# A change to a kernel

A Trainium2 kernel in raw Bass. Each change is traced through the code before it is run; then its result is given, and at the end why.

## The inputs

From the reference program:

~~~python
D_MODEL = 1024
BATCH = 1
SEQ = 512
DEPTH = 2
N_A = DEPTH // 2
N_B = DEPTH - N_A
N_VRES = max(N_A - 1, 0)
HEAD_DIM = 64
N_HEADS = D_MODEL // HEAD_DIM
D_FF = 4 * D_MODEL
DECAY_LORA = 64
AAA_LORA = 64
MV_LORA = 32
GATE_LORA = 160
Q_BLOCK = 128
N_MOD = 6
NORM_EPS = 1e-6
GN_EPS = 64e-5
L2_EPS = 1e-12
CTX_LEN = 256
GRID_W = 64
N_MIXERS = 2
EXPAND = 2
D_INNER = EXPAND * D_MODEL
MLSTM_HEADS = 4
MLSTM_HEAD_DIM = D_INNER // MLSTM_HEADS
CHUNK = 64
CONV_K = 3
FOURIER_GROUPS = 8
FOURIER_GROUP_DIM = D_INNER // FOURIER_GROUPS
N_MLSTM_LAYERS = (DEPTH + 1) // 2
N_FOURIER_LAYERS = DEPTH // 2
LAST_MLSTM = ((DEPTH - 1) // N_MIXERS) * N_MIXERS
EPS = 1e-6
H = MLSTM_HEADS
DH = MLSTM_HEAD_DIM
_drawn_inputs = setup_inputs
def setup_inputs(seed=0):
    out = dict(first_inputs(seed))
    for name, value in second_inputs(seed + 1).items():
        if name != "x":
            out[name + "_2"] = value
    return out
def setup_inputs(seed=0):
    import zlib
    import numpy as np
    out = dict(_drawn_inputs(seed))
    spreads = {}
    factors = {'rw_w1': 8.0,
     'rw_w2': 8.0,
     'rw_kk': 3.925,
     'rw_ka': 3.745,
     'rw_lnw': 4.175,
     'rw_lnb': 6.234,
     'kv_norm_g': 8.0,
     'kv_mod_b': 8.0,
     'kv_kg': 8.0,
     'fx_qg': 8.0,
     'm_conv_b_2': 2.97,
     'm_b_i_2': 8.0}
    for name, (base, spread) in spreads.items():
        noise = np.random.default_rng([zlib.crc32(name.encode()), seed]).standard_normal(out[name].shape)
        drawn = base * np.exp(spread * noise) if base else spread * noise
        out[name] = __import__('jax').numpy.asarray(drawn.astype(out[name].dtype))
    for name, factor in factors.items():
        out[name] = (out[name] * factor).astype(out[name].dtype)
    return out
~~~

## The kernel

This version passes the check below. Parts that the changes do not touch are left out, as marked.

~~~python
from contextlib import ExitStack
import numpy as np
import concourse.bass as bass
from concourse import mybir
F32 = mybir.dt.float32
F32R = mybir.dt.float32r
ACT = mybir.ActivationFunctionType
ALU = mybir.AluOpType
AX = mybir.AxisListType
ds = bass.ds
P = 128
T = 512
D = 1024
KT = D // P
# ... lines 15 to 19 left out
CH = 64
# ... lines 21 to 23 left out
RAW, SPL = 2, 2
NACC = 4
# ... lines 26 to 32 left out
def blocks(w, width=256, kt=8):
    w = np.asarray(w)
    rows, n = w.shape
# ... lines 36 to 44 left out
def stream(x):
    def mlp(i):
        up, down = x["mlp_up"][i], x["mlp_down"][i]
# ... lines 48 to 76 left out
    for h in range(4):
        c, after = slice(512 * h, 512 * (h + 1)), slice(512 * (h + 1), 512 * (h + 2))
        gate = np.zeros((1, P, 12, P), wif.dtype)
        for t in range(3):
            for d in range(2):
                part = wif[d, t, c].reshape(4, P, 8).transpose(1, 0, 2)
# ... lines 83 to 102 left out
def vectors(x):
# ... lines 104 to 116 left out
    v["kg"], v["qg"] = cols(np.tile(x["kv_kg"], 2)), cols(np.tile(x["fx_qg"][0], 2))
# ... lines 118 to 121 left out
    bias = np.zeros((P, 1), np.float32)
    for d in range(2):
        bias[64 * d:64 * d + 4, 0] = x["m_b_i_2"][0, d]
        bias[64 * d + 32:64 * d + 36, 0] = x["m_b_f_2"][0, d]
    v["bif"] = bias
# ... lines 127 to 129 left out
def constants():
    c = {}
    i = np.arange(P)
    same = i[:, None] // 64 == i[None] // 64
    c["ident"] = np.eye(P)
    c["ones"] = np.ones((P, P))
    c["head"] = same * 1.0
    t = np.arange(CH)
    c["mrec"] = np.concatenate([i[:, None] % CH < t[None], i[:, None] % CH <= t[None]], 1)
    c["eye"] = i[:, None] % CH == t[None]
# ... lines 140 to 145 stand in the diff
    c["zero"] = np.zeros((P, 1))
    c["epsg"] = np.full((P, 1), GN_EPS)
    return {k: np.asarray(v, np.float32) for k, v in c.items()}
def folded_channels():
    order = [np.concatenate([np.arange(P), [P], np.arange(2 * P - 1, P, -1)]) + 2 * P * g for g in range(ET // 2)]
    return np.concatenate(order)
def dft_tables():
    a = 2 * np.pi * (np.arange(256)[:, None] * np.arange(P + 1)[None] % 256) / 256
    sin = np.sin(a[:, :P])
    ch = np.concatenate([np.cos(a), sin], 1).reshape(2, P, HC).transpose(1, 0, 2)
    b = 2 * np.pi * (np.arange(T)[:, None] * np.arange(HC)[None] % T) / T
# ... lines 157 to 161 left out
def layout(x):
# ... lines 163 to 165 left out
    arrays = {
        "wst": np.concatenate([b for _, _, b in seq]),
        "vec": np.concatenate(list(vec.values()), 1),
        "con": np.concatenate(list(con.values()), 1),
# ... lines 170 to 180 left out
        at = 0
# ... lines 182 to 185 left out
class Dry:
# ... lines 187 to 189 left out
    tensor_copy = tensor_reduce = reciprocal = memset = dma_start = then_inc = wait_ge = nop = _same
    tensor_tensor_scan = affine_select = _same
class Engine:
    def __init__(self, book, name):
        self.book, self.name, self.latest = book, name, None
        self.made, self.took = {}, {}
    def up(self, sem):
        self.made[sem] = self.made.get(sem, 0) + 1
        self.latest = sem
        return sem, 1
# ... lines 200 to 207 left out
    def last(self):
        return self.latest, self.book.base.get(self.latest, 0) + self.made[self.latest]
    def need(self, sem, k=1):
        self.took[sem] = self.took.get(sem, 0) + k
        return sem, self.book.base.get(sem, 0) + self.took[sem]
    def again(self, sem):
        n = self.took.get(sem, 0)
        self.took[sem] = n + 1
        if isinstance(n, int) and n == 0:
            return []
        return [(sem, self.book.base.get(sem, 0) + n)]
    def loop(self, e, n, body):
# ... lines 220 to 223 left out
        def at(start, step, i):
            return {s: start.get(s, 0) + (i * step[s] if step[s] else 0) for s in step}
# ... lines 226 to 232 left out
        self.label, self.handle, self.base, self.made = label, handle, 0, 0
    def inc(self):
        self.made += 1
        return self.handle, 1
# ... lines 237 to 239 left out
    def at(self, n):
        return self.handle, self.base + n
class Book:
    def __init__(self, nc, ctx):
        self.nc, self.ctx, self.base, self.sems = nc, ctx, {}, {}
        self.spare, self.live, self.named = {}, [], []
        self.engines = [Engine(self, n) for n in ("pe", "act", "dve", "pool", "sp")]
    def sem(self, name):
        if name not in self.sems:
            self.sems[name] = self.ctx.enter_context(self.nc.semaphore(name))
        return self.sems[name]
    def flag(self, name):
        if name in self.spare or self.spare:
            s = self.spare.pop(name if name in self.spare else next(iter(self.spare)))
        else:
            again = sum(1 for n in self.named if n == name)
# ... lines 256 to 271 left out
def program(nc, A, out, plan, vat, cat):
    ctx = ExitStack()
    with ctx:
        book = Book(nc, ctx)
        PE, AC, VE, GP, SP = book.engines
        sem = book.sem
        signal = book.flag
        def fixed(name, shape, dt=F32):
            return ctx.enter_context(nc.sbuf_tensor(name, shape, dt))
# ... lines 281 to 299 left out
        def tiles(name, at, n=None, dt=F32, shape=None):
            shape = shape or [P, n, T]
            words = int(np.prod(shape[1:]))
            assert at * T + words <= NT * T, (name, at, words, NT)
            if name not in named:
                named[name] = nc.alloc_sbuf_tensor_at(name, shape, dt, offset=off0 + at * 2048)
            return named[name]
        ps = ctx.enter_context(nc.psum_tensor("ps", [P, 8, 512], F32))
        def V(name, i=None, n=1):
            at, width = vat[name]
            return vec[:, at:at + width] if i is None else vec[:, at + i:at + i + n]
        def C(name):
            at, width = cat[name]
            return con[:, at:at + width]
        ident, ones, head = C("ident"), C("ones"), C("head")
# ... lines 315 to 330 left out
        def settle(e):
            e.nop(nofuse=True)
# ... lines 333 to 395 left out
        acc_ready = sem("acc_ready")
        acc_free = [sem(f"acc_free{b}") for b in range(NACC)]
        turn = {"acc": 0, "banks": NACC}
# ... lines 399 to 485 left out
        def square(e, k, src, squared, summed, ring=None):
# ... lines 487 to 489 left out
        def square_sum(e, k, squared, summed, ring=None, to=7, n=4):
# ... lines 491 to 495 left out
        def root(e, rooted, at=7):
# ... lines 497 to 506 left out
        def norm_of_x(gain, shift, fresh=True):
# ... lines 508 to 557 left out
            def _(pool):
                for k, name in enumerate(LAGGED):
                    pool.memset(started[:, k:k + 1], 0.0).then_inc(*GP.up(sem(name)))
                pool.wait_ge(sem("con_loaded"), 16)
                split_weights(pool, SPL)
# ... lines 563 to 574 left out
            def _(pe):
                pe.wait_ge(sem("con_loaded"), 16)
                for k in range(KT):
                    square_sum(pe, k, squared, summed)
                spread_root(pe, inverted, spread)
# ... lines 580 to 609 left out
        with nc.Block() as block:
# ... lines 611 to 628 left out
            def _(sp):
                load_weights(sp, ahead(*rwkv_inputs)[0] - 1)
            @block.gpsimd
            def _(pool):
                split_weights(pool, ahead(*rwkv_inputs)[1] - 1)
# ... lines 634 to 673 left out
            def _(dve):
                def scale(k):
                    dve.scalar_tensor_tensor(x_sb[:, k], x_sb[:, k], coef[:, 0, k:k + 1], ps[:, 7], ALU.mult,
                                             ALU.mult).then_inc(*scaled.inc())
# ... lines 678 to 752 left out
                for n in range(2):
                    rr = slice(64 * n, 64 * n + 64)
# ... lines 755 to 772 left out
            def _(act):
# ... lines 774 to 777 left out
                def keep():
# ... lines 779 to 781 left out
                    act.activation(ps[:, 3 + parts_made[0] % 2], hpad[:, k, 1:], ACT.Copy,
                                   scale=stay[:, KT * j + k:KT * j + k + 1]).then_inc(*own_part.inc())
# ... lines 784 to 798 left out
                def hidden(x, func, hi, rows=slice(0, P)):
                    read_out(x, func, rows=rows)
                    act.wait_ge(*AC.last())
                    act.activation(hi, x, ACT.Copy).then_inc(*hid_high.inc())
                def hidden_half(n, func):
                    rr = slice(64 * n, 64 * n + 64)
                    hidden(hid[rr, 0], func, hidh[rr, 0], rr)
                def decays_of(g):
                    if g:
                        act.wait_ge(*keys_made.at(g))
                    act.activation(ps[:, 4], a_sb[:, g], ACT.Identity, bias=one_ka[:, g:g + 1],
                                   scale=V("pair", 5 * g + 1)).then_inc(*gain_made.inc())
# ... lines 811 to 815 left out
                    act.activation(ps[:, 7], r_sb[:, g], ACT.Copy).then_inc(*r_copied.inc())
                    c = cum[:, g % 2].rearrange("p (c t) -> p c t", t=CH)
                    act.activation(ep[:, g % 2, :, 1:], c, ACT.Exp, scale=-HALF).then_inc(*decays.inc())
                    act.activation(en[:, g % 2], cum[:, g % 2], ACT.Exp, scale=HALF).then_inc(*decays.inc())
# ... lines 820 to 827 left out
                for k in range(KT):
                    high(2)
                    read_out(r_sb[:, k], ACT.Copy)
# ... lines 831 to 833 left out
                hidden_half(1, ACT.Copy)
# ... lines 835 to 839 left out
                for k in range(KT):
                    high(1)
                    read_out(k_sb[:, k], ACT.Copy)
                    act.wait_ge(*AC.last())
                    if k >= 2:
                        act.wait_ge(*kk_summed.at(k - 1))
                    act.activation(ksq[:, k % 2], k_sb[:, k], ACT.Square, scale=kkw(k)).then_inc(*kk_squared.inc())
                for g in range(KT):
                    read_out(w_sb[:, g], ACT.Sigmoid, V("w0", g))
                    read_out(a_sb[:, g], ACT.Sigmoid, V("a0", g))
                    if g == 4:
                        act.wait_ge(*kk_summed.at(KT))
                        act.activation(kk_inv[:, 0], ps[:, 7, :64], ACT.Sqrt).then_inc(*kk_rooted.inc())
                decays_of(0)
                for g in range(KT):
# ... lines 855 to 861 stand in the diff
        tt = annex[:, 8:10].rearrange("p a (s t) -> p (a s) t", t=32)
        tn = annex[:, 10:12].rearrange("p a (s t) -> p (a s) t", t=32)
        tmp = annex[:, 12]
        t11 = [annex[:, 13:15].rearrange("p a t -> p (a t)"), arena[:, 69:71].rearrange("p a t -> p (a t)")]
        d_blk, d_inv, d_turn = (nc.dram_tensor(n, (2, P, 1024), F32, kind="Internal").ap()
# ... lines 867 to 913 left out
        before = {name: order[i - 7][0] for i, (name, _) in enumerate(order) if i >= 7}
        phase_start()
        with nc.Block() as block:
# ... lines 917 to 921 left out
            inverted, inv_out, inv_in = signal("blocks_inverted"), signal("inverse_out"), signal("inverse_in")
# ... lines 923 to 925 left out
            def rows(c2):
# ... lines 927 to 971 left out
            def _(pool):
# ... lines 973 to 975 left out
                for hf in HALVES:
                    pool.wait_ge(*blk_in.at(16 * (hf + 1)))
                    for s in range(1, 31):
                        n = 31 - s
                        part = tmp[:, :s * n].rearrange("p (i j) -> p i j", j=n)
                        row = tt[:, s:s + 1, s + 1:].broadcast_to([P, s, n])
# ... lines 982 to 989 left out
            def _(pe):
# ... lines 991 to 1001 left out
                def turned(unit, src):
                    begin(unit)
                    for c in range(4):
                        o = pe.transpose(ps[:, unit_bank[unit], P * c:P * c + P], src[:, P * c:P * c + P], ident)
                    end(o, unit)
# ... lines 1007 to 1016 left out
                def item(buf, i, n=CH):
                    return buf[:, n * i:n * i + n]
# ... lines 1019 to 1370 left out
        def linear(e, name, xhi, xlo, part=(0, None), nk=8, width=256, **kw):
# ... lines 1372 to 1382 left out
        def one_of(buf, i):
            return buf[:, ds(i, 1)].rearrange("p a t -> p (a t)")
        def add_to_x(e, gate, n=KT):
# ... lines 1386 to 1426 left out
            def _(sp):
                for n in range(8):
                    load_cond(sp, n)
                load_weights(sp, ahead(*names)[0])
            @block.gpsimd
            def _(pool):
                split_weights(pool, ahead(*names)[1])
            @block.tensor
            def _(pe):
                block_of(pe, firsts["g2"][1], 0, sgh, sgl, 2, D)
                pe.wait_ge(*PE.need(sem("x_ready"), KT))
                summed_blocks(pe, lambda j: block_of(pe, firsts["wo"][1] + j, 0, hh, hl, KT, 256), squared, summed)
# ... lines 1439 to 1445 left out
                    act.activation(hh[:, k], yg[:, k % 2], ACT.Copy).then_inc(*AC.up(sem("rounded")))
# ... lines 1447 to 1470 left out
                        dve.wait_ge(*VE.need(sem("rounded")))
# ... lines 1472 to 1506 left out
        def mlp_phase(layer, gain_no, context=False):
# ... lines 1508 to 1510 left out
            with nc.Block() as block:
# ... lines 1512 to 1543 left out
                def cond_ends(dve):
                    dve.wait_ge(*cond_used.at(NCOND))
                    chain = sem("dve")
# ... lines 1547 to 1577 left out
                def _(sp):
                    load_weights(sp, ahead(*names)[0])
                @block.gpsimd
                def _(pool):
                    split_weights(pool, ahead(*names)[1])
# ... lines 1583 to 1647 left out
                def _(dve):
                    def up_tile(n):
                        bank()
                        VE.skip(acc_ready, 1)
                        dve.wait_ge(*mid_high.at(n + 1))
                        dve.tensor_tensor(midl[n // KT % 2][:, n % KT], rsq[:, n % 4],
                                          midh[n // KT % 2][:, n % KT].bitcast(F32), ALU.subtract).then_inc(*mid_low.inc())
                    def down_tile(m):
                        b = bank()
                        dve.wait_ge(*VE.need(acc_ready))
                        dve.scalar_tensor_tensor(x_sb[:, m], ps[:, b], mod[layer][:, 40 + m:41 + m], x_sb[:, m], ALU.mult,
                                                 ALU.add).then_inc(*VE.up(acc_free[b]))
                    norm_dve(dve)
                    for at, (what, q) in enumerate(order):
                        if at == len(order) - 1:
                            if context:
                                dve.wait_ge(*c_rooted.at(1))
                                dve.reciprocal(cstat[:, 1], cstat[:, 0]).then_inc(*c_inverted.inc())
# ... lines 1666 to 1669 left out
                        if layer == 0 and at == 2:
                            gate = mod[0][:, 40:48]
                            dve.wait_ge(*cond_used.at(4))
                            dve.scalar_tensor_tensor(gate, gate, 1.0, V("modb0", 40, 8), ALU.add,
                                                     ALU.add).then_inc(*VE.up(sem("dve")))
                            dve.wait_ge(*VE.last())
# ... lines 1676 to 1679 left out
                                down_tile(k)
                            for n in range(NCOND):
                                if cond_slot[n] == KT * at + k:
                                    cond_block(dve, n)
        mlp_phase(0, 1)
        kk_sb, q_sb, g_sb = tiles("kk_sb", 32, KT), tiles("q_sb", 48, KT), tiles("g_sb", 56, KT)
# ... lines 1686 to 1692 stand in the diff
            norm_pe, norm_act, norm_dve, normed = norm_of_x(lambda k: coef[:, 4, k:k + 1], lambda k: kvm[:, k:k + 1])
            @block.sync
            def _(sp):
                load_weights(sp, ahead(*names)[0])
            @block.gpsimd
            def _(pool):
                split_weights(pool, ahead(*names)[1])
            @block.tensor
            def _(pe):
                norm_pe(pe)
                q0 = firsts["kvk"][1]
                block_by_tile(pe, q0, hh, hl, normed)
                block_of(pe, q0 + 1, 0, hh, hl, KT, 256)
                linear(pe, "kvk", hh, hl, part=(2, 4))
# ... lines 1707 to 1710 left out
            def _(act):
                norm_act(act)
                for k in range(KT):
                    b = bank()
                    act.wait_ge(*AC.need(acc_ready))
                    act.activation(kk_sb[:, k], ps[:, b], ACT.Copy).then_inc(*AC.up(acc_free[b]))
                b = bank()
                act.wait_ge(*AC.need(acc_ready))
                act.activation(f16[:, 0], ps[:16, b], ACT.Identity, bias=V("fb")[:16]).then_inc(*AC.up(acc_free[b]))
                act.wait_ge(*AC.last())
                act.activation(f16[:, 1], f16[:, 0], ACT.Abs).then_inc(*AC.up(sem("f_z")))
                act.wait_ge(*AC.last())
                act.activation(f16[:, 1], f16[:, 1], ACT.Exp, scale=-1.0).then_inc(*AC.up(sem("f_z")))
                act.wait_ge(*AC.last())
                act.activation(f16[:, 1], f16[:, 1], ACT.Ln, bias=1.0).then_inc(*AC.up(sem("f_z")))
            @block.vector
            def _(dve):
                norm_dve(dve)
                VE.skip(acc_ready, KT + 1)
                chain = sem("dve")
                dve.memset(f16[:, 3], 1.0).then_inc(*VE.up(chain))
                dve.wait_ge(*VE.need(sem("f_z"), 3))
                dve.tensor_scalar(f16[:, 2], f16[:, 0], 0.0, None, ALU.min).then_inc(*VE.up(chain))
                dve.wait_ge(*VE.last())
                dve.tensor_tensor(f16[:, 2], f16[:, 2], f16[:, 1], ALU.subtract).then_inc(*VE.up(chain))
                dve.wait_ge(*VE.last())
                dve.tensor_tensor_scan(f16[:, 0], f16[:, 3], f16[:, 2], 0.0, ALU.mult, ALU.add).then_inc(*VE.up(chain))
                dve.wait_ge(*VE.last())
                dve.tensor_scalar(fneg[:], f16[:, 0], -1.0, None, ALU.mult).then_inc(*VE.up(chain))
                turn["evac"] = KT + 1
                for j in range(4):
                    for t in range(4):
                        b = bank()
                        dve.wait_ge(*VE.need(acc_ready))
                        dve.tensor_copy(vtok[:, t, 256 * j:256 * j + 256],
                                        ps[:, b, :256]).then_inc(*VE.up(acc_free[b]))
        phase_start()
        with nc.Block() as block:
            norm_pe, norm_act, norm_dve, normed = norm_of_x(lambda k: coef[:, 2, k:k + 1], lambda k: mod[1][:, k:k + 1],
                                                            fresh=False)
            @block.vector
            def _(dve):
                norm_dve(dve)
            @block.sync
            def _(sp):
                load_weights(sp, ahead("fq")[0])
            @block.gpsimd
            def _(pool):
                split_weights(pool, ahead("fq")[1])
            @block.tensor
            def _(pe):
                q0 = firsts["fq"][1]
                block_by_tile(pe, q0, hh, hl, normed)
                block_of(pe, q0 + 1, 0, hh, hl, KT, 256)
                linear(pe, "fq", hh, hl, part=(2, 8))
            @block.scalar
            def _(act):
                norm_act(act)
                for to, func in ((q_sb, ACT.Copy), (g_sb, ACT.Sigmoid)):
                    def four(e, i):
                        for j in range(4):
                            b = bank()
                            e.wait_ge(*AC.need(acc_ready))
# ... lines 1774 to 1979 stand in the diff
            def _(sp):
                load_weights(sp, ahead("fo")[0])
            squared, summed = signal("x_squared"), signal("square_summed")
            @block.gpsimd
            def _(pool):
                split_weights(pool, ahead("fo")[1])
            @block.tensor
            def _(pe):
                summed_blocks(pe, lambda j: block_of(pe, firsts["fo"][1] + j, 0, oh, ol, KT, 256), squared, summed)
            @block.scalar
            def _(act):
                squares_of_x(act, squared, summed)
            @block.vector
            def _(dve):
                add_to_x_once(dve, lambda m: mod[1][:, 16 + m:17 + m])
        mlp_phase(1, 3, context=True)
        h2h, h2l = (tiles(n, a, dt=F32R, shape=[P, KT, TA]) for n, a in (("h2h", 8), ("h2l", 20)))
        LAT = slice(TX, TA)
        sq2 = tiles("sq2", 38, 4)
        d_keep = nc.dram_tensor("d_keep", (P, KT, T), F32, kind="Internal").ap()
        HM = 4
        xms = [tiles(f"xm{j}", at, shape=[P, 4, TA]) for j, at in enumerate((32, 0))]
# ... lines 2002 to 2005 left out
        rowt = fixed("rowt", [P, NACC])
# ... lines 2007 to 2019 left out
        with nc.Block() as block:
# ... lines 2021 to 2024 left out
            rooted, inverted, spread = signal("rooted"), signal("inverted"), signal("root_spread")
            x_final, x_kept = signal("x_final"), signal("x_kept")
            squared, summed = signal("x_squared"), signal("square_summed")
            rooted2, inverted2, spread2 = signal("rooted_again"), signal("inverted_again"), signal("root_spread_again")
            scaled, rounded, parted = signal("h_scaled"), signal("h_rounded"), signal("h_parted")
# ... lines 2030 to 2039 left out
            def _(sp):
                sp.wait_ge(*x_final.at(KT))
                sp.dma_start(d_keep, x_sb[:]).then_inc(*x_kept.dma())
                load_weights(sp, ahead(*names)[0])
            @block.gpsimd
            def _(pool):
                split_weights(pool, ahead(*names)[1])
# ... lines 2047 to 2100 left out
            def _(act):
# ... lines 2102 to 2108 left out
                def silu(h, m):
                    act.wait_ge(*AC.need(sem("conv_done")))
                    act.activation(xc[:, m % 2], xc[:, m % 2], ACT.Silu,
                                   bias=V("convb", 4 * h + m)).then_inc(*AC.up(sem("silu")))
# ... lines 2113 to 2115 left out
                def round_h(n):
                    src, gain, norm, shift, k, part, width = h_of(n)
# ... lines 2118 to 2237 left out
            def _(act):
                act.wait_ge(*AC.need(sem("gz_ready")))
                act.activation(gl[:], gz[:], ACT.Abs).then_inc(*AC.up(sem("gl")))
                act.wait_ge(*AC.last())
                act.activation(gl[:], gl[:], ACT.Exp, scale=-1.0).then_inc(*AC.up(sem("gl")))
                act.wait_ge(*AC.last())
                act.activation(gl[:], gl[:], ACT.Ln, bias=1.0).then_inc(*AC.up(sem("gl")))
            @block.vector
            def _(dve):
                def step(o, s=None):
                    o.then_inc(*VE.up(s or sem("dve")))
                    dve.wait_ge(*VE.last())
# ... lines 2250 to 2314 left out
                    pe.matmul(ps[:, 6 + n % 2], one, nrow[rr, n % 2], start=True, stop=True).then_inc(*PE.up(sem("spread")))
# ... lines 2316 to 2362 left out
                    act.wait_ge(*AC.need(sem("spread")))
# ... lines 2364 to 2420 left out
                def step(o, s=None):
                    o.then_inc(*VE.up(s or sem("dve")))
                    dve.wait_ge(*VE.last())
# ... lines 2424 to 2486 left out
        def gated(e, func, free=None):
# ... lines 2488 to 2508 left out
            def _(pool):
                split_weights(pool, ahead("o")[1])
            @block.tensor
            def _(pe):
                linear(pe, "o", h2h, h2l, tokens=((TX, T),))
            @block.scalar
            def _(act):
                AC.loop(act, 4, lambda e, i: gated(e, ACT.Sigmoid, lambda j: AC.again(sem(f"gt_used{j}"))))
# ... lines 2517 to 2533 left out
                def _(sp):
                    load_weights(sp, ahead(name)[0])
                @block.gpsimd
                def _(pool):
                    split_weights(pool, ahead(name)[1])
                @block.tensor
                def _(pe):
                    linear(pe, name, xhi, xlo, **kw)
# ... lines 2542 to 2567 left out
                def _(sp):
                    load_weights(sp, ahead(name)[0])
                @block.gpsimd
                def _(pool):
                    split_weights(pool, ahead(name)[1])
# ... lines 2573 to 2582 left out
                def _(act):
                    squares_of_x(act, squared, summed)
                @block.vector
                def _(dve):
                    add_to_x_once(dve, gate)
# ... lines 2588 to 2612 left out
            def _(pool):
                split_weights(pool, ahead("fu")[1])
# ... lines 2615 to 2735 left out
            def _(act):
                root(act, rooted)
            @block.tensor
            def _(pe):
                spread_root(pe, inverted, spread)
            @block.vector
            def _(dve):
                inverse_root(dve, rooted, inverted)
                dve.wait_ge(*spread.at(1))
                for k in range(KT):
                    dve.scalar_tensor_tensor(res[:, k], x_sb[:, k], V("normf", k), ps[:, 7], ALU.mult,
                                             ALU.mult).then_inc(*res_ready.inc())
            @block.sync
            def _(sp):
                for j in range(4):
                    sp.wait_ge(*res_ready.at(2 * j + 2))
                    sp.dma_start(out[:, 2 * j:2 * j + 2], res[:, 2 * j:2 * j + 2]).then_inc(*out_written.dma())
                sp.wait_ge(*out_written.at(64))
# ... lines 2754 to 2765 left out
~~~

## The check

Each version is built for the chip and then run in the instruction-level simulator with its race detector on. The run must end, and the outputs must be finite and agree with the reference within bounds. A version can fail by a data race, a semaphore race, a deadlock, NaN or inf, wrong values, a read of memory that it has not written, or a refusal by the build. The simulator fills memory that was never written with NaN and refuses most reads of bytes that still belong to an earlier tile.

## Change 1, to the kernel above

~~~diff
--- before.py
+++ after.py
@@ -140,6 +140,8 @@
     c["centre"] = np.eye(P) - same / 64
     c["keep"] = np.tile(np.arange(T) % CH != 0, (P, 1))
     c["causal"] = np.where(i[None] <= i[:, None], 0.0, -1e30)
+    c["pick"] = (i[:, None] < 48) & (i[:, None] // 16 != 1) & (i[:, None] % 16 == np.arange(16)[None])
+    c["slide"] = np.arange(30)[None] == 14 + i[:, None] // 64
     c["fwd"] = (i[:, None] <= i[None]) * 1.0
     c["rev"] = (i[:, None] >= i[None]) * 1.0
     c["epsn"] = np.full((P, 1), NORM_EPS)
@@ -855,7 +857,6 @@
                     if g + 1 < KT:
                         decays_of(g + 1)
                     read_out(v_sb[:, g], ACT.Copy)
-        pair_sel = fixed("pair_sel", [16, P])
         annex = nc.alloc_sbuf_tensor_at("annex", [P, 16, T], F32, offset=ring_at)
         tb = [arena[:, 16], annex[:, 15]]
         yinv, ysq = tiles("yinv", 73, shape=[P, 2, 64]), tiles("ysq", 17, 2)
@@ -1686,7 +1687,6 @@
         vtok = tiles("vtok", 40, shape=[P, 4, D])
         f16 = tiles("f16", 64, shape=[16, 4, T])
         fneg = tiles("fneg", 68, shape=[16, T])
-        ftok = fixed("ftok", [P, 4, 16])
         phase_start()
         with nc.Block() as block:
             names = ("kvk", "kvf", "kvv")
@@ -1774,206 +1774,241 @@
                             settle(e)
                             e.activation(one_of(to, 4 * i + j), ps[:, b], func).then_inc(*AC.up(acc_free[b]))
                     AC.loop(act, 2, four)
-        fall = tiles("fall", 8, 16)
-        qk_sq = tiles("qk_sq", 72, 2)
-        qk_rms = tiles("qk_rms", 30, shape=[P, 2, 64])
-        rows = tiles("rows", 26, shape=[16, 2, T])
+        lengths = tiles("lengths", 8, shape=[16, 2, T])
+        qk_sq = tiles("qk_sq", 70, 4)
+        rms_split, f_split = tiles("rms_split", 26, 2, F32R), tiles("f_split", 28, 1, F32R)
+        pair_rows = tiles("pair_rows", 29, shape=[P, KT, P], dt=F32R)
+        unit_r, pick_r = tiles("unit_r", 31, shape=[P, 2, P], dt=F32R), tiles("pick_r", 24, shape=[P, 16], dt=F32R)
+        qgs = fixed("qgs", [P, 1])
+        LOW = slice(32, 48)
         phase_start()
         with nc.Block() as block:
+            cleared, picked, f_high = signal("rows_cleared"), signal("pick_rounded"), signal("f_high")
+            squared, summed = [signal("q_squared"), signal("k_squared")], signal("qk_summed")
+            rooted, inverted, root_high = signal("qk_rooted"), signal("qk_inverted"), signal("root_high")
+            sides = (q_sb, kk_sb)
+            @block.gpsimd
+            def _(pool):
+                pool.memset(rms_split[:].bitcast(F32), 0.0).then_inc(*cleared.inc())
+                pool.memset(f_split[:].bitcast(F32), 0.0).then_inc(*cleared.inc())
             @block.tensor
             def _(pe):
-                for t in range(4):
-                    o = pe.transpose(ps[:, 7, 16 * t:16 * t + 16], f16[:, 0, P * t:P * t + P], ident[:16, :16])
-                o.then_inc(*PE.up(sem("f_turned")))
-                def two_heads(e, i):
-                    for j in range(2):
-                        e.wait_ge(*PE.need(sem("qk_squared")))
-                        for t in range(4):
-                            o = e.matmul(ps[:, 5 + j, ds(2 * i + 16 * t, 2)], qk_sq[:, j, P * t:P * t + P],
-                                         head[:, 0:P:64], start=True, stop=True)
-                        o.then_inc(*PE.up(sem("qk_sum")))
-                PE.loop(pe, KT, two_heads)
-                for h in range(16):
-                    for w in PE.again(acc_free[h % 4]):
-                        pe.wait_ge(*w)
-                    pe.matmul(ps[:, h % 4], ident[:16, h:h + 1].broadcast_to([16, P]), fneg[:], start=True,
-                              stop=True).then_inc(*PE.up(acc_ready))
-                pe.wait_ge(*PE.need(sem("qk_inverse")))
                 for j in range(2):
-                    for t in range(4):
-                        o = pe.transpose(ps[:16, 5 + j, P * t:P * t + P], qk_rms[:, j, 16 * t:16 * t + 16], ident)
-                    o.then_inc(*PE.up(sem("qk_rows")))
+                    for k in range(KT):
+                        pe.wait_ge(*squared[j].at(k + 1))
+                        o = pe.matmul(ps[:16, 5 + j], C("slide")[:, 14 - 2 * k:30 - 2 * k], qk_sq[:, 2 * j + k % 2],
+                                      start=k == 0, stop=k == KT - 1)
+                        o.then_inc(*summed.inc())
             @block.scalar
             def _(act):
-                def two_heads(e, i):
-                    for j, src in enumerate((q_sb, kk_sb)):
-                        e.wait_ge(sem("qk_sum"), book.base[sem("qk_sum")] + 2 * i + j - 1)
-                        settle(e)
-                        e.activation(qk_sq[:, j], one_of(src, i), ACT.Square).then_inc(*AC.up(sem("qk_squared")))
-                AC.loop(act, KT, two_heads)
-                act.wait_ge(sem("qk_sum"), book.base[sem("qk_sum")] + 2 * KT)
-                act.activation(qk_rms[:], ps[:, 5:7, :64], ACT.Sqrt, bias=C("epsn"),
-                               scale=1.0 / 64).then_inc(*AC.up(sem("qk_rms")))
-                for h in range(16):
-                    act.wait_ge(*AC.need(acc_ready))
-                    act.activation(fall[:, h], ps[:, h % 4], ACT.Copy).then_inc(*AC.up(acc_free[h % 4]))
-                act.wait_ge(*AC.need(sem("qk_rows"), 2))
-                act.activation(rows[:], ps[:16, 5:7], ACT.Copy).then_inc(*AC.up(sem("rows_ready")))
+                def root_of(j):
+                    act.wait_ge(*summed.at(KT * (j + 1)))
+                    act.activation(lengths[:, j], ps[:16, 5 + j], ACT.Sqrt, bias=C("epsn")[:16],
+                                   scale=1.0 / 64).then_inc(*rooted.inc())
+                def high_of(j):
+                    act.wait_ge(*inverted.at(j + 1))
+                    act.activation(rms_split[:16, j], lengths[:, j], ACT.Copy).then_inc(*root_high.inc())
+                for k in range(KT):
+                    if k >= 2:
+                        act.wait_ge(*summed.at(k - 1))
+                    act.activation(qk_sq[:, k % 2], q_sb[:, k], ACT.Square).then_inc(*squared[0].inc())
+                act.activation(pick_r[:], C("pick"), ACT.Copy).then_inc(*picked.inc())
+                act.activation(unit_r[:, 0], ident, ACT.Copy)
+                act.activation(unit_r[:, 1], C("causal"), ACT.Copy)
+                act.wait_ge(*cleared.at(2))
+                act.activation(f_split[:16, 0], fneg[:], ACT.Copy).then_inc(*f_high.inc())
+                root_of(0)
+                act.wait_ge(*picked.at(1))
+                for k in range(KT):
+                    row = pick_r[:, 2 * k:2 * k + 2].bitcast(F32).rearrange("p (h c) -> p h c", c=1)
+                    act.activation(pair_rows[:, k].rearrange("p (h c) -> p h c", h=2), row.broadcast_to([P, 2, 64]), ACT.Copy)
+                high_of(0)
+                root_of(1)
+                high_of(1)
             @block.vector
             def _(dve):
-                dve.wait_ge(*VE.need(sem("f_turned")))
-                dve.tensor_copy(ftok[:], ps[:, 7, :64].rearrange("p (t h) -> p t h", h=16)).then_inc(*VE.up(sem("dve")))
-                dve.wait_ge(*VE.need(sem("qk_rms")))
-                dve.reciprocal(qk_rms[:], qk_rms[:]).then_inc(*VE.up(sem("qk_inverse")))
-        qn, kn = tiles("qn", 24, shape=[P, T]), tiles("kn", 25, shape=[P, T])
-        vp = tiles("vp", 28, shape=[P, 4, P])
-        otile = tiles("otile", 29, shape=[P, T])
-        sc, pr = tiles("sc", 64, 4), tiles("pr", 68, 2)
-        ptr = tiles("ptr", 70, 4)
+                def low_of(j):
+                    dve.wait_ge(*root_high.at(j + 1))
+                    dve.tensor_tensor(rms_split[LOW, j], lengths[:, j], rms_split[:16, j].bitcast(F32), ALU.subtract)
+                def inverse_of(j):
+                    dve.wait_ge(*rooted.at(j + 1))
+                    dve.reciprocal(lengths[:, j], lengths[:, j]).then_inc(*inverted.inc())
+                dve.tensor_scalar(qgs[:], V("qg", 0), 0.125, None, ALU.mult)
+                for k in range(KT):
+                    if k >= 2:
+                        dve.wait_ge(*summed.at(KT + k - 1))
+                    dve.tensor_tensor(qk_sq[:, 2 + k % 2], kk_sb[:, k], kk_sb[:, k], ALU.mult).then_inc(*squared[1].inc())
+                    if k == 1:
+                        dve.wait_ge(*f_high.at(1))
+                        dve.tensor_tensor(f_split[LOW, 0], fneg[:], f_split[:16, 0].bitcast(F32), ALU.subtract)
+                    if k == 1:
+                        inverse_of(0)
+                        low_of(0)
+                inverse_of(1)
+                low_of(1)
+        otile = tiles("otile", 25, shape=[P, T])
+        pr, ptr = tiles("pr", 64, 4), [tiles(f"ptr{b}", 8 + 4 * b, 4) for b in range(2)]
         oh, ol = tiles("oh", 48, KT, F32R), tiles("ol", 32, KT, F32R)
-        sm = fixed("sm", [P, 4, 3])
-        qgs = fixed("qgs", [P, 1])
-        ftp = fixed("ftp", [P, 4, 2])
-        items = [(h, t) for h in range(2) for t in range(4)]
-        NI = len(items)
-        score_bank = [0, 1, 2, 0, 1, 2, 0, 1]
+        sums = fixed("sums", [P, 4, 2, 4])
+        top = fixed("top", [P, 4])
+        NI = 8 * KT
         phase_start()
-        scored, read, turned_read = sem("scores"), sem("scores_read"), sem("turned_read")
         with nc.Block() as block:
+            scaled, normed = signal("scale_spread"), signal("qk_normed")
+            scored, topped, raised = signal("scores"), signal("max_ready"), signal("exp_done")
+            turned, copied, totalled = signal("p_turned"), signal("p_copied"), signal("values_done")
+            inverse, spread = signal("sum_inverse"), signal("sum_spread")
+            gated, weighted, rounded, parted = signal("o_gated"), signal("o_weighted"), signal("o_rounded"), signal("o_parted")
+            def item(n):
+                return n // 8, n // 4 % 2, n % 4
             @block.tensor
             def _(pe):
-                def prepare(e):
-                    e.wait_ge(*PE.need(sem("pair_ready")))
-                    for j, b in enumerate((3, 7)):
-                        o = e.matmul(ps[:, b], pair_sel[:], rows[:, j], start=True, stop=True)
-                    o.then_inc(*PE.up(sem("scale_ready")))
-                    e.wait_ge(*PE.need(sem("qk_normed")))
-                def scores(e, i, n, free=None):
-                    h, t = items[n]
+                def scale(i):
+                    if i:
+                        pe.wait_ge(*normed.at(2 * i))
+                    if i >= 2:
+                        pe.wait_ge(*weighted.at(i - 1))
+                    for j in range(2):
+                        pe.matmul(ps[:, 6 + j], pair_rows[:, i], rms_split[:, j], start=True,
+                                  stop=True).then_inc(*scaled.inc())
+                def scores(n):
+                    i, h, t = item(n)
+                    if n % 8 == 0:
+                        pe.wait_ge(*normed.at(2 * i + 2))
+                    if n >= 3:
+                        pe.wait_ge(*raised.at(n - 2))
+                    rr, w = slice(64 * h, 64 * h + 64), P * (t + 1)
+                    pe.matmul(ps[:, n % 3, :w], q_sb[rr, i, P * t:P * t + P], kk_sb[rr, i, :w], start=True, stop=False)
+                    pe.matmul(ps[:, n % 3, :w], pick_r[:, 2 * i + h:2 * i + h + 1].broadcast_to([P, P]), f_split[:, 0, :w],
+                              start=False, stop=False)
+                    pe.matmul(ps[:, n % 3, P * t:w], unit_r[:, 0], unit_r[:, 1], start=False, stop=True).then_inc(*scored.inc())
+                def turn(n):
+                    t = n % 4
+                    pe.wait_ge(*raised.at(n + 1))
+                    if n >= 2:
+                        pe.wait_ge(*copied.at(n - 1))
+                    for k in range(t + 1):
+                        o = pe.transpose(ps[:, 3 + n % 2, P * k:P * k + P], pr[:, n % 4, P * k:P * k + P], ident)
+                    o.then_inc(*turned.inc())
+                def values(g):
+                    i, h = g // 2, g % 2
+                    pe.wait_ge(*copied.at(4 * g + 4))
+                    if h == 0 and i:
+                        pe.wait_ge(*gated.at(i))
                     rr = slice(64 * h, 64 * h + 64)
-                    if free is not None:
-                        e.wait_ge(read, book.base.get(read, 0) + NI * i + free + 1)
-                    e.matmul(ps[:, score_bank[n], :P * (t + 1)], qn[rr, P * t:P * t + P], kn[rr, :P * (t + 1)],
-                             start=True, stop=True).then_inc(*PE.up(scored))
-                def turned(e, i, n):
-                    h, t = items[n]
-                    e.wait_ge(*PE.need(sem("p_ready")))
-                    if n >= 2:
-                        e.wait_ge(turned_read, book.base.get(turned_read, 0) + NI * i + n - 1)
-                    for s in range(t + 1):
-                        o = e.transpose(ps[:, 4 + n % 2, P * s:P * s + P], pr[:, n % 2, P * s:P * s + P], ident)
-                    o.then_inc(*PE.up(sem("p_turned")))
-                def values(e, i, h):
-                    rr = slice(64 * h, 64 * h + 64)
-                    if h == 0:
-                        e.wait_ge(*PE.need(sem("v_copied")))
-                        e.wait_ge(sem("o_gated"), book.base.get(sem("o_gated"), 0) + 2 * i)
-                    e.wait_ge(turned_read, book.base.get(turned_read, 0) + NI * i + 4 * h + 4)
-                    for s in range(4):
-                        o = e.matmul(ps[rr, 6, P * s:], vp[:, s, rr], ptr[:, s, P * s:], start=s == 0, stop=s == 3)
-                    o.then_inc(*PE.up(sem("o_done")))
-                def turn_of(e, i, more=True):
-                    scores(e, i, 2)
-                    for n in range(NI):
-                        if n + 3 < NI:
-                            scores(e, i, n + 3, n)
-                        elif more and n == 5:
-                            prepare(e)
-                        elif more:
-                            scores(e, i, n - 6, n)
-                        if n == 4:
-                            values(e, i, 0)
-                        turned(e, i, n)
-                    values(e, i, 1)
-                prepare(pe)
-                scores(pe, 0, 0)
-                scores(pe, 0, 1)
-                PE.loop(pe, KT - 1, turn_of)
-                turn_of(pe, KT - 1, more=False)
+                    for k in range(4):
+                        o = pe.matmul(ps[rr, 5, P * k:], vtok[:, k, 64 * g:64 * g + 64], ptr[g % 2][:, k, P * k:], start=k == 0,
+                                      stop=k == 3)
+                    o.then_inc(*totalled.inc())
+                def spread_sums(i):
+                    pe.wait_ge(*inverse.at(i + 1))
+                    if i + 1 < KT:
+                        pe.wait_ge(*normed.at(2 * i + 4))
+                    for t in range(4):
+                        for h in range(2):
+                            o = pe.matmul(ps[64 * h:64 * h + 64, 6, P * t:P * t + P],
+                                          sums[:, i % 2 + 2, h, t:t + 1].broadcast_to([P, 64]), ident, start=True, stop=True)
+                    o.then_inc(*spread.inc())
+                scale(0)
+                scores(0)
+                scores(1)
+                for n in range(NI):
+                    if n + 2 < NI:
+                        scores(n + 2)
+                    turn(n)
+                    if n % 4 == 1 and n > 4:
+                        values(n // 4 - 1)
+                    if n % 8 == 0 and n:
+                        spread_sums(n // 8 - 1)
+                    if n % 8 == 4 and n + 4 < NI:
+                        scale(n // 8 + 1)
+                values(2 * KT - 1)
+                spread_sums(KT - 1)
             @block.scalar
             def _(act):
-                def select(e, i):
-                    for h in range(2):
-                        src = ident[:16, ds(2 * i + h, 1)] if not isinstance(i, int) else ident[:16, 2 * i + h:2 * i + h + 1]
-                        o = e.activation(pair_sel[:, 64 * h:64 * h + 64], src.broadcast_to([16, 64]), ACT.Copy)
-                    o.then_inc(*AC.up(sem("pair_ready")))
-                def exp(e, n):
-                    h, t = items[n]
+                def exp(n):
+                    i, h, t = item(n)
                     w = P * (t + 1)
-                    e.wait_ge(*AC.need(sem("max_ready")))
-                    e.activation(pr[:, n % 2, :w], sc[:, n % 4, :w], ACT.Exp, bias=sm[:, n % 4, 0:1],
-                                 accum_out=sm[:, n % 4, 1:2]).then_inc(*AC.up(sem("exp_done")))
-                def turn_of(e, i, more=True):
-                    for n, (h, t) in enumerate(items):
-                        if n + 1 < NI:
-                            exp(e, n + 1)
-                        elif more:
-                            exp(e, 0)
-                        e.wait_ge(*AC.need(sem("p_turned")))
-                        e.activation(ptr[:, 0:t + 1, P * t:P * t + P], ps[:, 4 + n % 2, :P * (t + 1)].rearrange(
-                            "p (s t) -> p s t", t=P), ACT.Copy).then_inc(*AC.up(turned_read))
-                        if n == 0:
-                            e.activation(vp[:], vtok[:, :, ds(i * P, P)], ACT.Copy).then_inc(*AC.up(sem("v_copied")))
-                        if n == 1 and more:
-                            select(e, i + 1)
-                select(act, 0)
-                exp(act, 0)
-                AC.loop(act, KT - 1, turn_of)
-                turn_of(act, KT - 1, more=False)
+                    act.wait_ge(*topped.at(n + 1))
+                    if n >= 4:
+                        act.wait_ge(*turned.at(n - 3))
+                    if n % 8 == 0 and i >= 2:
+                        act.wait_ge(*inverse.at(i - 1))
+                    act.activation(pr[:, n % 4, :w], ps[:, n % 3, :w], ACT.Exp, bias=top[:, n % 4:n % 4 + 1],
+                                   accum_out=sums[:, i % 2, h, t:t + 1]).then_inc(*raised.inc())
+                def copy(n):
+                    t, g = n % 4, n // 4
+                    act.wait_ge(*turned.at(n + 1))
+                    if t == 0 and g >= 2:
+                        act.wait_ge(*totalled.at(g - 1))
+                    act.activation(ptr[g % 2][:, 0:t + 1, P * t:P * t + P],
+                                   ps[:, 3 + n % 2, :P * (t + 1)].rearrange("p (s t) -> p s t", t=P),
+                                   ACT.Copy).then_inc(*copied.inc())
+                def round_of(i):
+                    act.wait_ge(*weighted.at(i + 1))
+                    act.activation(oh[:, i], otile[:], ACT.Copy).then_inc(*rounded.inc())
+                exp(0)
+                exp(1)
+                for n in range(NI):
+                    copy(n)
+                    if n + 2 < NI:
+                        exp(n + 2)
+                    if n % 8 == 4 and n > 8:
+                        round_of(n // 8 - 1)
+                round_of(KT - 1)
             @block.vector
             def _(dve):
-                chain = sem("dve")
-                dve.tensor_scalar(qgs[:], V("qg", 0), 0.125, None, ALU.mult).then_inc(*VE.up(chain))
-                dve.wait_ge(*VE.last())
-                def step(e, o, s=chain):
-                    o.then_inc(*VE.up(s))
-                    e.wait_ge(*VE.last())
-                def prepare(e, i):
-                    e.tensor_copy(ftp[:], ftok[:, :, ds(2 * i, 2)]).then_inc(*VE.up(chain))
-                    e.wait_ge(*VE.need(sem("scale_ready")))
-                    e.scalar_tensor_tensor(qn[:], one_of(q_sb, i), qgs[:, 0:1], ps[:, 3], ALU.mult,
-                                           ALU.mult).then_inc(*VE.up(chain))
-                    step(e, e.scalar_tensor_tensor(kn[:], one_of(kk_sb, i), V("kg", 0), ps[:, 7], ALU.mult,
-                                                   ALU.mult), sem("qk_normed"))
-                def softmax(e, i, n):
-                    h, t = items[n]
-                    k, w = n % 4, P * (t + 1)
-                    e.wait_ge(*VE.need(scored))
-                    step(e, e.scalar_tensor_tensor(sc[:, k, :w], ps[:, score_bank[n], :w], ftp[:, t, h:h + 1],
-                                                   one_of(fall, 2 * i + h)[:, :w], ALU.add, ALU.add), read)
-                    step(e, e.tensor_tensor(sc[:, k, P * t:w], sc[:, k, P * t:w], C("causal"), ALU.add))
-                    e.tensor_reduce(sm[:, k, 0:1], sc[:, k, :w], AX.X, ALU.max,
-                                    negate=True).then_inc(*VE.up(sem("max_ready")))
-                def divide(e, n):
-                    h, t = items[n]
-                    k, w = n % 4, P * (t + 1)
-                    e.wait_ge(*VE.need(sem("exp_done")))
-                    step(e, e.reciprocal(sm[:, k, 2:3], sm[:, k, 1:2]))
-                    e.tensor_scalar(pr[:, n % 2, :w], pr[:, n % 2, :w], sm[:, k, 2:3], None,
-                                    ALU.mult).then_inc(*VE.up(sem("p_ready")))
-                def gate(e, i, h):
-                    rr = slice(64 * h, 64 * h + 64)
-                    e.wait_ge(*VE.need(sem("o_done")))
-                    step(e, e.tensor_tensor(otile[rr], ps[rr, 6], one_of(g_sb, i)[rr], ALU.mult), sem("o_gated"))
-                def turn_of(e, i, more=True):
-                    for n in range(NI):
-                        divide(e, n)
-                        if n + 2 < NI:
-                            softmax(e, i, n + 2)
-                        elif more:
-                            softmax(e, i + 1, n - 6)
-                        if n == 5 and more:
-                            prepare(e, i + 1)
-                        if n == 5:
-                            gate(e, i, 0)
-                    gate(e, i, 1)
-                    step(e, e.tensor_copy(one_of(oh, i), otile[:]))
-                    step(e, e.tensor_tensor(one_of(ol, i), otile[:], one_of(oh, i).bitcast(F32), ALU.subtract))
-                prepare(dve, 0)
-                softmax(dve, 0, 0)
-                softmax(dve, 0, 1)
-                VE.loop(dve, KT - 1, turn_of)
-                turn_of(dve, KT - 1, more=False)
+                def norm(i, j):
+                    x, gain = ((q_sb, qgs[:, 0:1]), (kk_sb, V("kg", 0)))[j]
+                    dve.wait_ge(*scaled.at(2 * i + j + 1))
+                    dve.scalar_tensor_tensor(x[:, i], x[:, i], gain, ps[:, 6 + j], ALU.mult, ALU.mult).then_inc(*normed.inc())
+                def maximum(n):
+                    w = P * (n % 4 + 1)
+                    dve.wait_ge(*scored.at(n + 1))
+                    if n >= 4:
+                        dve.wait_ge(*raised.at(n - 3))
+                    dve.tensor_reduce(top[:, n % 4:n % 4 + 1], ps[:, n % 3, :w], AX.X, ALU.max, negate=True).then_inc(*topped.inc())
+                def inverse_of(i):
+                    dve.wait_ge(*raised.at(8 * i + 8))
+                    if i >= 2:
+                        dve.wait_ge(*spread.at(i - 1))
+                    dve.reciprocal(sums[:, i % 2 + 2], sums[:, i % 2]).then_inc(*inverse.inc())
+                def gate(i):
+                    dve.wait_ge(*totalled.at(2 * i + 2))
+                    if i:
+                        dve.wait_ge(*parted.at(i))
+                    dve.tensor_tensor(otile[:], ps[:, 5], g_sb[:, i], ALU.mult).then_inc(*gated.inc())
+                def weigh(i):
+                    dve.wait_ge(*spread.at(i + 1))
+                    dve.wait_ge(*gated.at(i + 1))
+                    dve.tensor_tensor(otile[:], otile[:], ps[:, 6], ALU.mult).then_inc(*weighted.inc())
+                def part(i):
+                    dve.wait_ge(*rounded.at(i + 1))
+                    dve.tensor_tensor(ol[:, i], otile[:], oh[:, i].bitcast(F32), ALU.subtract).then_inc(*parted.inc())
+                norm(0, 0)
+                norm(0, 1)
+                maximum(0)
+                maximum(1)
+                for n in range(NI):
+                    if n + 2 < NI:
+                        maximum(n + 2)
+                    i, at = n // 8, n % 8
+                    if at == 0 and i:
+                        inverse_of(i - 1)
+                    elif at == 2 and i:
+                        gate(i - 1)
+                    elif at == 3 and i:
+                        weigh(i - 1)
+                    elif at == 6 and i:
+                        part(i - 1)
+                    if at == 4 and i + 1 < KT:
+                        norm(i + 1, 0)
+                    elif at == 5 and i + 1 < KT:
+                        norm(i + 1, 1)
+                inverse_of(KT - 1)
+                gate(KT - 1)
+                weigh(KT - 1)
+                part(KT - 1)
         phase_start()
         with nc.Block() as block:
             @block.sync
~~~

### Trace

**Step 1. The hunks in order.**
- Constants: adds `pick` [128,16] and `slide` [128,30] to `con`.
- Removes the fixed buffers `pair_sel` and `ftok`.
- First block: new tiles `lengths` (8-9), `qk_sq` (70-73), `rms_split` (26-27), `f_split` (28), `pair_rows` (29-30), `unit_r` (31) and `pick_r` (24). Sums of squares go to banks 5 and 6, with new signals.
- Second block: tiles `otile` (25), `pr` (64-67), `ptr0`/`ptr1` (8-15), `oh` (48-55), `ol` (32-39); fixed `sums` and `top`. Loops become 64 unrolled items. Banks 0-2 hold scores, 3-4 transposes, 5 values, 6-7 scales, and 6 also the sum spread.

**Step 2. Space and shapes.** Fixed bytes removed per partition: 512 (`pair_sel`), 256 (`ftok`), 48 (`sm`), 32 (`ftp`). Added: 184 (`con`), 128 (`sums`), 16 (`top`). The total shrinks. `pair_rows` is 8·128 = 1024 words, two tiles, 29-30; `unit_r` starts at 31 and takes half a tile, below `ol` at 32.

**Step 3. Does `slide` select the right head?** Slice `14 - 2 * k:30 - 2 * k` is 16 wide: k=0 gives 14:30, k=7 gives 0:16. Column m is one where 14-2k+m = 14 + p//64, so m = 2k + p//64. Row m of `ps[:16, 5 + j]` is head m's sum over eight accumulating matmuls.

**Step 4. First-block order.** ACT writes q squares for k=0,1 freely. At k=2 it waits `summed` 1, after slot 0 was read. DVE at k=2 waits `summed` 9, the k=0 matmul of j=1. Could DVE's pause at k==1 block PE? `f_high` needs only ACT's eight squares and `cleared`; `rooted` 1 needs `summed` 8, the j=0 group, which depends on ACT alone. `root_high` 1 needs `inverted` 1, already given. DVE then goes on to k=7, `summed` reaches 16, and `root_of(1)`, `inverse_of(1)`, `high_of(1)`, `low_of(1)` run in turn. No cycle.

**Step 5. Bytes of the split tiles.** GpSimd clears all 128 partitions of `rms_split` and `f_split`; ACT waits `cleared.at(2)` before either write. DVE's low parts follow through `f_high` and `root_high`. Rows 0-15 hold the high part and 32-47 the low; `pick` is one on both and zero on 16-31. DVE's two SBUF inputs both start at partition 0, so the quadrant hang the Trainium skill describes for VectorE does not arise. The same-engine read of `lengths` after the reciprocal passes through `root_high`. `pair_rows` reads `pick_r` after `picked.at(1)`.

**Step 6. Does the arithmetic stay the same?** The old score added a per-query term (`ftp`) and a per-key term (`fall`, copied from `fneg`). The new one adds only `fneg`, split in two; a constant per query row cancels in softmax. `unit_r[:, 0]` transposed times `unit_r[:, 1]` yields `causal[query, key]` on columns `P*t:w`. Zero times -1e30 stays zero, and each row keeps its unmasked diagonal. The q gain is qg·0.125 and the k gain kg. Weights are unnormalised; the inverse sum multiplies the output. `spread_sums` yields row value inv[n] for query n, on partitions 64h to 64h+63. Equivalent.

**Step 7. Score banks and slots.** `scores(3)` reuses bank 0 after `raised.at(1)`; exp 0 itself waited for maximum 0, so both readers are done. `pr` slot: exp(4) waits `turned.at(1)`. `top` slot: maximum(4) waits `raised.at(1)`. Transposes: `turn(2)` waits `copied.at(1)`. `ptr0` for g=2: copy(8) waits `totalled.at(1)`. `values` reads block k from column 128k on, and copies t≥k wrote exactly those.

**Step 8. Bank 6, used twice.** `scale(1)` at n=4 waits `normed.at(2)`. `spread_sums(0)` at n=8 waits `normed.at(4)`, so norm(1) has read bank 6. `scale(2)` at n=12 waits `weighted.at(1)`. Is the last trip covered, with no `scale(8)` and no `normed` wait? `spread_sums(7)` waits `inverse.at(8)`. Before that inverse DVE passed `part(6)`, which waits `rounded.at(7)`, and ACT's round waited `weighted.at(7)`. So weigh(6) had completed; the chain holds.

**Step 9. Bank 5 and `otile`.** `values(2i)` waits `gated.at(i)`; `values(2i+1)` follows on other quadrants. The h=0 start clears only quadrants 0-1, by the skill's PSUM zero region. `gate(i)` waits `parted.at(i)`, itself after ACT's round; `weigh` waits `gated`.

**Step 10. Can the second block stall?** Pair boundary at n=8:
- PE issues `scores(10)`, `turn(8)`, then waits `inverse.at(1)`.
- DVE does maximum(10), then `inverse_of(0)`, needing `raised` 8 only.
- PE n=9: `values(1)` needs `copied` 8.
- DVE n=10: gate(0) needs `totalled` 2; n=11: weigh(0) needs `spread` 1.
- PE n=12: `scale(2)` needs `weighted` 1, issued at DVE 11.
- DVE 12 and 13 take norms; PE n=14 issues `scores(16)` on `normed` 6.
- ACT rounds at n=12; DVE parts at n=14.

Each wait looks backwards. At the end `values(15)`, `spread_sums(7)`, gate, weigh, `round_of(7)`, `part(7)` follow in order.

**Step 11. Overlaid tiles.** `oh[:, i]` lies on `q_sb[:, i]` and `ol[:, i]` on `kk_sb[:, i]`. They are written after `weighted.at(i+1)`, hence after every score of pair i. `pr` lies on `f16`, whose readers have gone; `ptr0` lies on `lengths`, dead after the first block.

**Step 12. Sums.** exp of pair 2 waits `inverse.at(1)` before reusing slot 0; `inverse_of(2)` waits `spread.at(1)` before slot 2. Both closed.

**Step 13. Block boundary.** `low_of(1)`, `unit_r` and `pair_rows` carry no increment and are read in the next block. `phase_start` is left out. The removed code likewise wrote `rows` and read it on PE in the next block with no wait on `rows_ready`, but PE's wait on `pair_ready`, raised by a later ACT activation, covers that write, so it does not prove draining at the boundary. The F32R matmul reading bytes cleared through an F32 view is also a builder matter; the Trainium skill does not say.

**Step 14. Weighing.** No printed line gives a fault. The riskiest access is the last `spread_sums` write to bank 6, closed by `dve.wait_ge(*rounded.at(i + 1))` in `part` ahead of `inverse_of(KT - 1)`. The residue is the unseen boundary and the builder's view of the F32R operands. The forecast is a pass.

Verdict before the run: it passes the check (chance of passing: 76 in 100).

### Result

The version passed the check. It also gave the right result on a Trainium2 chip.

## Why change 1 passed

A near version failed with a data race:

~~~text
PsumBankConflict: PSUM bank conflict (core 0): PE WRITE(ps) and the earlier PE WRITE(ps) both use PSUM bank 1, partitions 0-31, and nothing orders them: the earlier instruction is PE instruction #5566 and engine PE is only synchronized with PE instructions through #5556. PSUM collision: two Tensor Engine matmuls from different row tiles (stationary operands at SBUF partitions 64 and 0, tiling mode 64x128) write the same PSUM bank quadrant (partitions 0-127 and 0-127) without ordering. The PE array runs different row tiles of one tiling mode concurrently; on trn2 this is NRT error 1004 (PSUM_COLLISION) at 4 or more fp32 columns per matmul and silently wrong sums at 1-2 columns.
[cut]
~~~

From that version to this one:

~~~diff
--- before.py
+++ after.py
@@ -1870,5 +1870,5 @@
                         pe.wait_ge(*weighted.at(i - 1))
                     for j in range(2):
-                        pe.matmul(ps[:, 6 + j], pair_rows[:48, i], rms_split[:48, j], start=True,
+                        pe.matmul(ps[:, 6 + j], pair_rows[:, i], rms_split[:, j], start=True,
                                   stop=True).then_inc(*scaled.inc())
                 def scores(n):
@@ -1880,5 +1880,5 @@
                     rr, w = slice(64 * h, 64 * h + 64), P * (t + 1)
                     pe.matmul(ps[:, n % 3, :w], q_sb[rr, i, P * t:P * t + P], kk_sb[rr, i, :w], start=True, stop=False)
-                    pe.matmul(ps[:, n % 3, :w], pick_r[:48, 2 * i + h:2 * i + h + 1].broadcast_to([48, P]), f_split[:48, 0, :w],
+                    pe.matmul(ps[:, n % 3, :w], pick_r[:, 2 * i + h:2 * i + h + 1].broadcast_to([P, P]), f_split[:, 0, :w],
                               start=False, stop=False)
                     pe.matmul(ps[:, n % 3, P * t:w], unit_r[:, 0], unit_r[:, 1], start=False, stop=True).then_inc(*scored.inc())
~~~

The place most easily broken is bank `n % 3` in `scores(n)`, where three matmuls accumulate with no wait between them. For h=1 the first takes its stationary operand from `q_sb[rr, i, ...]` at partitions 64 to 127.

In the near version the second used `pick_r[:48, ...]` and `f_split[:48, 0, :w]`, starting at partition 0. The message reports row tiles 64 and 0 in tiling mode 64x128, both writing bank 1. The likely pair is n=4, the first h=1 item: 4 % 3 = 1, w = 128 columns.

The passing line `pick_r[:, 2 * i + h:2 * i + h + 1].broadcast_to([P, P]), f_split[:, 0, :w]` spans all 128 rows, so the two are no longer row tiles of one mode. The added rows contribute nothing: `pick` requires `i[:, None] < 48`, and `pool.memset(f_split[:].bitcast(F32), 0.0)` clears the rest.

The rule stands in the message and in the Trainium skill's PSUM page. That page elsewhere says matmul writes land in issue order; its row-tile passage and the message limit that. The removed code was safe because `scores` wrote one matmul per item, and a bank was reused only after the wait on `scores_read` covered the earlier item in it. The `scale` edit is not named by the printed part of the message. The near version on a chip: not run.

The trace in hindsight. The outcome was right, but the trace never met the real risk: step 7 orders the readers of the score banks and no step asks which row tiles the three matmuls in one bank use. Step 14 names the bank 6 write as riskiest, while the near run broke in bank 1. Steps 8 to 10 hold on recount: `scale(2)` waits `weighted` 1, `scores(16)` waits `normed` 6, and `spread_sums(7)` follows `part(6)`. Step 13 left open the block boundary and a builder rule for F32R operands cleared through an F32 view; the pass of the check, its build included, and the right result on the chip settle both for this kernel.

To carry over. When matmuls with different contraction partitions are accumulated into one PSUM bank quadrant, list each stationary operand's start partition and the tiling mode, rows and columns, and check that no two unordered ones are different row tiles of one tiling mode.
